# Moving the weighted one-hot construction of the dense expert build from the Vector engine to GpSimd, interleaved with the row gathers

A Trainium2 kernel in raw Bass, reviewed for correctness before it was run.

## The reference

~~~python
import jax, jax.numpy as jnp
from jax import lax
import numpy as np
D_MODEL = 1024
BATCH = 1
SEQ = 1024
DEPTH = 1
DEC_BATCH = 1
DEC_SEQ = 32
PAST_LEN = 1024
CHUNK = 64
D_MIX = D_MODEL
D_RET = D_MIX // 2
H_RET = 4
DK_RET = D_RET // H_RET
DV_RET = DK_RET
D_CONV = D_MIX - D_RET
CONV_W = 3
D_IN = 4 * D_RET + 3 * D_CONV
ROPE_THETA = 10000.0
RMS_EPS = 1e-6
PEER_HEADS = 8
N_KEYS = 128
N_EXPERTS = N_KEYS * N_KEYS
PEER_TOPK = 16
D_KEY = 256
D_KEY_HALF = D_KEY // 2
PEER_BLOCK = 256
kernel_name = "hybrid_retention_shortconv_peer_stream_step"
def rms_scale(x):
    xf = x.astype(jnp.float32)
    return xf * lax.rsqrt(jnp.mean(xf * xf, axis=-1, keepdims=True) + RMS_EPS)
def rmsnorm(x, g):
    return (rms_scale(x) * g.astype(jnp.float32)).astype(x.dtype)
def retention_log_decay():
    return np.log1p(-np.exp2(-5.0 - np.arange(H_RET))).astype(np.float32)
def rotary(x, pos):
    half = x.shape[-1] // 2
    inv = ROPE_THETA ** (-jnp.arange(half, dtype=jnp.float32) / half)
    ang = pos.astype(jnp.float32)[:, None] * inv[None, :]
    cos = jnp.cos(ang).astype(x.dtype)
    sin = jnp.sin(ang).astype(x.dtype)
    x1, x2 = x[..., :half], x[..., half:]
    return jnp.concatenate([x1 * cos - x2 * sin, x1 * sin + x2 * cos], axis=-1)
def retention_block(state, q, k, v):
    L = q.shape[2]
    lg = jnp.asarray(retention_log_decay())
    idx = jnp.arange(L, dtype=jnp.float32)
    dist = jnp.abs(idx[:, None] - idx[None, :])
    intra_decay = jnp.exp(lg[:, None, None] * dist).astype(q.dtype)
    q_decay = jnp.exp(lg[:, None] * (idx + 1.0)).astype(q.dtype)
    k_decay = jnp.exp(lg[:, None] * (L - 1.0 - idx)).astype(q.dtype)
    chunk_decay = jnp.exp(lg * L).astype(q.dtype)
    scores = jnp.einsum('bhid,bhjd->bhij', q, k) * intra_decay
    o = (jnp.einsum('bhij,bhje->bhie', scores, v)
         + jnp.einsum('bhid,bhde->bhie', q * q_decay[..., None], state))
    new_state = (chunk_decay[:, None, None] * state
                 + jnp.einsum('bhjd,bhje->bhde', k * k_decay[..., None], v))
    return o, new_state
def retention(state, q, k, v):
    B, H, L, _ = q.shape
    if L <= CHUNK:
        return retention_block(state, q, k, v)
    n = L // CHUNK
    def to_chunks(t):
        return jnp.moveaxis(t.reshape(B, H, n, CHUNK, t.shape[-1]), 2, 0)
    def step(s, qkv):
        o, s_new = retention_block(s, qkv[0], qkv[1], qkv[2])
        return s_new, o
    s_fin, o = lax.scan(step, state, (to_chunks(q), to_chunks(k), to_chunks(v)))
    o = jnp.moveaxis(o, 0, 2).reshape(B, H, L, v.shape[-1])
    return o, s_fin
def short_conv(buf, u, w):
    L = u.shape[1]
    ext = jnp.concatenate([buf.astype(u.dtype), u], axis=1)
    y = w[0] * ext[:, 0:L]
    for j in range(1, CONV_W):
        y = y + w[j] * ext[:, j:j + L]
    return y, ext[:, L:]
def peer(x, wq, keys1, keys2, u_tab, v_tab):
    shp = x.shape
    xt = x.reshape(-1, shp[-1])
    T = xt.shape[0]
    n_blk = -(-T // PEER_BLOCK)
    pad = n_blk * PEER_BLOCK - T
    xt = jnp.pad(xt, ((0, pad), (0, 0))).reshape(n_blk, PEER_BLOCK, shp[-1])
    def block(xb):
        q = (xb @ wq).reshape(PEER_BLOCK, PEER_HEADS, 2, D_KEY_HALF)
        s1 = jnp.einsum('thd,hnd->thn', q[:, :, 0], keys1)
        s2 = jnp.einsum('thd,hnd->thn', q[:, :, 1], keys2)
        v1, i1 = lax.top_k(s1, PEER_TOPK)
        v2, i2 = lax.top_k(s2, PEER_TOPK)
        cand = (v1[..., :, None] + v2[..., None, :]).reshape(PEER_BLOCK, PEER_HEADS, PEER_TOPK * PEER_TOPK)
        cidx = (i1[..., :, None] * N_KEYS + i2[..., None, :]).reshape(PEER_BLOCK, PEER_HEADS, PEER_TOPK * PEER_TOPK)
        top_s, sel = lax.top_k(cand, PEER_TOPK)
        eidx = jnp.take_along_axis(cidx, sel, axis=-1)
        gate = jax.nn.softmax(top_s.astype(jnp.float32), axis=-1).astype(xb.dtype)
        act = jax.nn.gelu(jnp.einsum('td,thkd->thk', xb, u_tab[eidx]))
        return jnp.einsum('thk,thkd->td', gate * act, v_tab[eidx])
    out = lax.map(block, xt)
    return out.reshape(-1, shp[-1])[:T].reshape(shp)
def layer(x, ret_state, conv_buf, pos0, g_mix, w_in, conv_w, w_out, g_ffn, wq, keys1, keys2, u_tab, v_tab):
    B, L, _ = x.shape
    h = rmsnorm(x, g_mix)
    proj = h @ w_in
    q, k, v, g, gb, gc, hc = jnp.split(
        proj, [D_RET, 2 * D_RET, 3 * D_RET, 4 * D_RET, 4 * D_RET + D_CONV, 4 * D_RET + 2 * D_CONV], axis=-1)
    def heads(t):
        return t.reshape(B, L, H_RET, -1).transpose(0, 2, 1, 3)
    pos = pos0 + jnp.arange(L, dtype=jnp.int32)
    q = rotary(heads(q), pos) * (DK_RET ** -0.5)
    k = rotary(heads(k), pos)
    o, ret_new = retention(ret_state, q, k, heads(v))
    o = rms_scale(o).astype(x.dtype)
    o = o.transpose(0, 2, 1, 3).reshape(B, L, D_RET) * jax.nn.silu(g)
    conv_y, conv_new = short_conv(conv_buf, gc * hc, conv_w)
    c = gb * conv_y
    x = x + jnp.concatenate([o, c], axis=-1) @ w_out
    x = x + peer(rmsnorm(x, g_ffn), wq, keys1, keys2, u_tab, v_tab)
    return x, ret_new, conv_new
def setup_inputs(seed: int = 0) -> dict:
    key = jax.random.key(seed)
    ks = jax.random.split(key, 16)
    nrm = jax.random.normal
    f32 = jnp.float32
    return {
        "x_prompt": nrm(ks[0], (BATCH, SEQ, D_MODEL), f32),
        "x_sample": nrm(ks[1], (DEC_BATCH, DEC_SEQ, D_MODEL), f32),
        "state_ret": nrm(ks[2], (DEPTH, DEC_BATCH, H_RET, DK_RET, DV_RET), f32),
        "state_conv": nrm(ks[3], (DEPTH, DEC_BATCH, CONV_W - 1, D_CONV), f32),
        "norm_mix_g": 1.0 + 0.02 * nrm(ks[4], (DEPTH, D_MODEL), f32),
        "w_in": nrm(ks[5], (DEPTH, D_MODEL, D_IN), f32) * D_MODEL ** -0.5,
        "conv_w": nrm(ks[6], (DEPTH, CONV_W, D_CONV), f32) * CONV_W ** -0.5,
        "w_out": nrm(ks[7], (DEPTH, D_MIX, D_MODEL), f32) * D_MIX ** -0.5,
        "norm_ffn_g": 1.0 + 0.02 * nrm(ks[8], (DEPTH, D_MODEL), f32),
        "peer_wq": nrm(ks[9], (DEPTH, D_MODEL, PEER_HEADS * D_KEY), f32) * D_MODEL ** -0.5,
        "peer_keys1": nrm(ks[10], (DEPTH, PEER_HEADS, N_KEYS, D_KEY_HALF), f32) * D_KEY_HALF ** -0.5,
        "peer_keys2": nrm(ks[11], (DEPTH, PEER_HEADS, N_KEYS, D_KEY_HALF), f32) * D_KEY_HALF ** -0.5,
        "peer_u": nrm(ks[12], (DEPTH, N_EXPERTS, D_MODEL), f32) * D_MODEL ** -0.5,
        "peer_v": nrm(ks[13], (DEPTH, N_EXPERTS, D_MODEL), f32) * PEER_HEADS ** -0.5,
        "norm_final_g": 1.0 + 0.02 * nrm(ks[14], (D_MODEL,), f32),
    }
def reference(x_prompt, x_sample, state_ret, state_conv, norm_mix_g, w_in, conv_w, w_out,
              norm_ffn_g, peer_wq, peer_keys1, peer_keys2, peer_u, peer_v, norm_final_g):
    yp, ys = x_prompt, x_sample
    bp = x_prompt.shape[0]
    rp_list, cp_list, rs_list, cs_list = [], [], [], []
    for l in range(DEPTH):
        w = (norm_mix_g[l], w_in[l], conv_w[l], w_out[l], norm_ffn_g[l],
             peer_wq[l], peer_keys1[l], peer_keys2[l], peer_u[l], peer_v[l])
        r0 = jnp.zeros((bp, H_RET, DK_RET, DV_RET), x_prompt.dtype)
        c0 = jnp.zeros((bp, CONV_W - 1, D_CONV), x_prompt.dtype)
        yp, rp, cp = layer(yp, r0, c0, 0, *w)
        ys, rs, cs = layer(ys, state_ret[l].astype(x_sample.dtype), state_conv[l], PAST_LEN, *w)
        rp_list.append(rp)
        cp_list.append(cp)
        rs_list.append(rs)
        cs_list.append(cs)
    y_prompt = rmsnorm(yp, norm_final_g)
    y_sample = rmsnorm(ys, norm_final_g)
    new_state_ret_prompt = jnp.stack(rp_list)
    new_state_conv_prompt = jnp.stack(cp_list)
    new_state_ret_sample = jnp.stack(rs_list)
    new_state_conv_sample = jnp.stack(cs_list)
    return (y_prompt, y_sample, new_state_ret_prompt, new_state_conv_prompt, new_state_ret_sample, new_state_conv_sample)
_drawn_inputs = setup_inputs
def setup_inputs(seed=0):
    import zlib
    import numpy as np
    out = dict(_drawn_inputs(seed))
    spreads = {}
    factors = {'norm_ffn_g': 2.89, 'norm_final_g': 2.874}
    for name, (base, spread) in spreads.items():
        noise = np.random.default_rng([zlib.crc32(name.encode()), seed]).standard_normal(out[name].shape)
        drawn = base * np.exp(spread * noise) if base else spread * noise
        out[name] = __import__('jax').numpy.asarray(drawn.astype(out[name].dtype))
    for name, factor in factors.items():
        out[name] = (out[name] * factor).astype(out[name].dtype)
    return out
~~~

## The kernel before

This version passed the check below.

Parts that the change does not touch are left out, as marked.

~~~python
from contextlib import ExitStack
import concourse.bass as bass
from concourse import mybir
F32 = mybir.dt.float32
I32 = mybir.dt.int32
U32 = mybir.dt.uint32
ALU = mybir.AluOpType
ACT = mybir.ActivationFunctionType
AX_X = mybir.AxisListType.X
P = 128
D = 1024
KC = D // P
SEQ = 1024
DEC = 32
TOK = SEQ + DEC
TILES = SEQ // P
SAMPLE = TILES
H = 4
RET = H * P
CH = (D - RET) // P
PH = 8
BLK = 2 * PH
NK = 128
TOPK = 16
STEPS = PH * TOPK
QUADS = P // DEC
TOTAL = TILES * STEPS + STEPS // QUADS
RING = 7
BUFFERS = 3
UNIT = 256
RET_UNITS = 4 * RET // UNIT
CONV_UNITS = 3 * CH
EPS = 1e-6
LOWEST = -3.0e38
GROUPS = [(0, 1), (2, 3, 4), (5, 6, 7, SAMPLE)]
FIRST = -2 * STEPS
LAST = TOTAL + 16
FIRST_USE = [FIRST + 24, 48, 365]
RET_EVERY = [4, 3, 3]
CONV_EVERY = [4, 4, 4]
MIX_AT = [FIRST + 60, 130, 460]
MIX_EVERY = 21
PASS_EVERY = 16
SECOND_RET = [-139, -118, -114, -110, -106, 0, 1, 3]
SECOND_CONV = [14, 20, 6, 9]
SECOND_CONV_EVERY = [1, 1, 1, 1]
LATER = (4, 6, 7, SAMPLE)
LATER_AT = {4: (374, 11), 6: (654, 16), 7: (775, 10), SAMPLE: (853, 13)}
KEPT = RET // P
FIRST_ROOT = -121
CONSTS_AT = -165
QUADS_AT = 7 * STEPS + 64
QUADS_IN = 0
QUADS_AT_V = 780
SPLIT = 2
DENSE = (1, 2, 3, 4, 5)
FULL = [t for t in range(TILES + 1) if t not in DENSE]
HALVES = 8
DENSE_FIRST = DENSE[0] * STEPS
DENSE_END = (DENSE[-1] + 1) * STEPS
ROW_SLOTS = RING + 2
GROUP4 = 4
GROUPS4 = P // GROUP4
BLOCK = 32
BLOCKS = P // BLOCK
PER_BLOCK = BLOCK // GROUP4
CHUNK = 4
CHUNKS = NK // CHUNK
UNITS = CHUNKS * len(DENSE) * 2
V_DEEP = 2
W_DEEP = 6
def build_at(t):
    return (t + 1) * STEPS + 1
def group4_at(t, q):
    return build_at(t) + 3 + ((q * 15) // 4 if t != DENSE[-1] else (q * 3) // 2)
BUILT = group4_at(DENSE[-1], GROUPS4) + 4
DENSE_AT = BUILT + 2
# ... lines 78 to 81 left out
RINGS = [(0, tuple(range(RING))), (DENSE_END, (0, 1, 2, 3, RING, RING + 1)),
# ... lines 83 to 86 left out
SLOTS = [slot_of(g) for g in range(TOTAL)]
# ... lines 88 to 91 left out
LANDINGS = [landing_of(g) for g in range(TOTAL)]
# ... lines 93 to 144 left out
TURNS = [(x_turn_at(t), t, "x") for t in range(TILES + 1)]
# ... lines 146 to 153 left out
PASSES = [(0, 0, (0,), -130, 4, 0), (0, 1, (0,), 2, 16, 0), (0, 2, (0,), 13, 3, 1), (0, 3, (0,), 20, 3, 1)]
# ... lines 155 to 158 left out
ON_CHIP = {n: p[1] for n, p in enumerate(PASSES) if p[2] == (0,) or p[2] == (1,) and p[1] in (2, 3)}
SCORED = {(2, 3, 4): [(2, 0), (4, 2), (3, 7)], (5, 6, 7, SAMPLE): [(5, 0), (7, 2), (SAMPLE, 4), (6, 7)],
          (0, 1): [(0, 0), (1, 7)], (0,): [(0, 0)], (1,): [(1, 0)]}
SCORES = [(h, t) for _, h, tiles, *_ in PASSES for t, _ in SCORED[tiles]]
# ... lines 163 to 171 left out
SECOND_FIRST = [n for n, p in enumerate(PASSES) if p[0] == 1][0]
LEFT_WQ = 6
# ... lines 174 to 189 left out
CHOICES = sorted(SCORES, key=lambda c: choose_at(*c))
PROMPT = [c for c in CHOICES[1:] if c[1] not in LATER]
# ... lines 192 to 223 left out
USES = [uses_of(j) for j in range(len(GROUPS))]
USES_BEFORE = [sum(len(u) for u in USES[:j]) for j in range(len(GROUPS) + 1)]
# ... lines 226 to 253 left out
KEPT_CONV = 4
STREAM = sorted(
# ... lines 256 to 262 left out
ITEM = {x[2:]: i for i, x in enumerate(STREAM)}
HELD = ITEM["wout", 1, 0]
# ... lines 265 to 269 left out
BUFFER = buffers()
# ... lines 271 to 286 left out
GATES = sorted(((t, first, last) for t in range(TILES + 1) for first, last in batches_of(t)),
# ... lines 288 to 292 left out
def layer_kernel(nc, xT, x, w_ret, w_conv, w_out, wq, keysT, uv, g_mix, g_ffn, g_fin, conv_par,
                 ret_state, cos_sin, decay_p, decay_s, edge_p, edge_s, block_decay, ident, sel, iota,
                 y, out_ret_p, out_ret_s, out_conv_p, out_conv_s):
    with ExitStack() as ctx:
        def sb(name, shape, dt=F32):
            return ctx.enter_context(nc.sbuf_tensor(name, shape, dt))
        def sem(name):
            return ctx.enter_context(nc.semaphore(name))
# ... lines 301 to 331 left out
        x1_kept = nc.dram_tensor("x1_kept", (len(DENSE), P, D), F32, kind="Internal").ap()
        w_spread = nc.dram_tensor("w_spread", (len(DENSE), CHUNKS, P, CHUNK * P), F32, kind="Internal").ap()
# ... lines 334 to 364 left out
        QW = D // QUADS
# ... lines 366 to 436 left out
        FIRST_PARTS = [(0, D // 2), (D // 2, 3 * D // 4), (3 * D // 4, D)]
# ... lines 438 to 447 left out
        expert_sum = ctx.enter_context(nc.psum_tensor("expert_sum", [P, D], F32))
        x1_ps = ctx.enter_context(nc.psum_tensor("x1_ps", [P, D], F32))
        tp = ctx.enter_context(nc.psum_tensor("tp", [P, 2, 512], F32))
        mm = ctx.enter_context(nc.psum_tensor("mm", [P, 2, 512], F32))
# ... lines 452 to 513 left out
        TAKEN = dict(act=act_took, dve=dve_took)
# ... lines 515 to 547 left out
        CONSTS = [
            (edge_p_sb[:, :, :], edge_p), (decay_p_sb[:, :, :], decay_p), (iota_sb[:, :], iota),
            (edge_s_sb[:, :, :], edge_s), (decay_s_sb[:, :, :], decay_s),
        ]
        def wait(eng, s, value):
            if value > 0:
                eng.wait_ge(s, value)
        def advance(programs, slot):
            for p in programs:
                while p[1] <= slot:
# ... lines 558 to 579 left out
        def _(sp):
# ... lines 581 to 719 left out
            def load_x(t):
# ... lines 721 to 727 left out
                elif t in (4, 7):
                    yield end_of(t - 4) + 2
                    sp.wait_ge(x1_saved, 16 * (t - 3 - DENSE[0] + 1))
                    sp.wait_ge(xn_ready, t - 2)
                    wait(sp, xn_placed, t - 4)
                else:
                    yield mix_at(SAMPLE) + 20
# ... lines 735 to 753 left out
            def save_x1(t):
                yield out_at(t) + 13
                sp.wait_ge(x1_ready, t + 1)
                wait(sp, x1_saved, 16 * DENSE.index(t))
                sp.dma_start(x1_kept[DENSE.index(t)], x1_of(t)).then_inc(x1_saved, 16)
            def store_spread(t):
                for b in range(BLOCKS):
                    yield group4_at(t, (b + 1) * PER_BLOCK) + 2
                    i = DENSE.index(t)
                    sp.wait_ge(w_copied, i * GROUPS4 + (b + 1) * PER_BLOCK)
                    sp.dma_start(w_spread[i, :, :, b * CHUNK * BLOCK:(b + 1) * CHUNK * BLOCK].rearrange("c p n -> p c n"),
                                 staging.rearrange("p (c n) -> p c n", c=CHUNKS)).then_inc(w_stored, 16)
# ... lines 766 to 773 left out
            def load_v():
                rows = uv.rearrange("(c i p) n -> c p i n", i=CHUNK, p=P)
                for c in range(CHUNKS):
# ... lines 777 to 779 left out
                    elif c == 1:
                        sp.wait_ge(w_stored, 16 * BLOCKS * len(DENSE))
                        sp.wait_ge(w_built, GROUPS4 * len(DENSE))
                    else:
                        sp.wait_ge(unit_done, (c - 1) * 2 * len(DENSE))
# ... lines 785 to 790 left out
                        sp.wait_ge(w_stored, 16 * BLOCKS * len(DENSE))
                        sp.wait_ge(queried, 2 * len(PASSES))
                        sp.wait_ge(chosen, pick(PH - 1, 6) + 1)
                    elif m >= W_DEEP:
                        sp.wait_ge(unit_done, 2 * (m - W_DEEP) + 2)
                    sp.dma_start(w_rows[m % W_DEEP], w_spread[i, c]).then_inc(w_in_rows[m % W_DEEP], 16)
            def store_sums():
                yield unit_at(UNITS) + 4
                for i, t in enumerate(DENSE):
                    sp.wait_ge(end_step, len(DENSE) + 3 + i)
                    sp.dma_start(y[t * P:(t + 1) * P, :], sums[i]).then_inc(end_out, 16)
            def store_y(t):
                n = rows_of(t)
                yield sum_root_at(t) + 5
                sp.wait_ge(y_ready, full_index(t) + 1)
                if t == SAMPLE:
                    for q in range(2):
                        store_quarter(sp, q)
                    return
                sp.dma_start(y[t * P:t * P + n, :], xn[0:n, t % 2, :]).then_inc(y_out[t], 16)
            def store_states():
                j = len(GROUPS) - 1
                yield out_at(SAMPLE)
                sp.wait_ge(tails_ready, 2 * CH)
                sp.dma_start(out_conv_p, new_tail[:, :, 0, :]).then_inc(tails_out, 16)
                sp.dma_start(out_conv_s, new_tail[:, :, 1, :]).then_inc(tails_out, 16)
                yield mix_at(SAMPLE) + 20
                sp.wait_ge(gated, TILES + 1)
                sp.dma_start(out_ret_p, state_p[:, :, :]).then_inc(state_out, 16)
                sp.dma_start(out_ret_s, state_s[:, :, :]).then_inc(state_out, 16)
            programs = started(load_first(), load_stream(), load_consts(), load_last(),
                               *[load_x_ahead(t) for t in range(2, TILES + 1)],
                               *[load_x(t) for t in range(TILES + 1)],
                               *[load_cs(t) for t in range(TILES + 1)], *[save_x1(t) for t in DENSE[:-1]],
                               *[store_spread(t) for t in DENSE], load_sums(), load_v(), load_spread(),
                               *[store_y(t) for t in FULL], store_sums(), store_states())
            for slot in range(FIRST, LAST + 1):
                advance(programs, slot)
            sp.wait_ge(state_out, 32)
            sp.wait_ge(tails_out, 32)
            for t in FULL:
                y_stored(sp, t)
            sp.wait_ge(end_out, 16 * len(DENSE))
        @block.gpsimd
        def _(pool):
            for g in range(TOTAL):
                t, k = tile_of(g)
                if t == SAMPLE:
                    if k == 0:
                        pool.wait_ge(quads_idx, QUADS)
                elif g == 0:
                    pool.wait_ge(best_first, 1)
                elif g == 1:
                    pool.wait_ge(chosen_first, 1)
                elif k % TOPK == (TOPK // 2 if t == 0 and k < TOPK else 0):
                    pool.wait_ge(chosen, pick(k // TOPK, t) + 1)
                whole, half = steps_before(g)
                if whole is not None:
                    pool.wait_ge(slot_free, full_before(whole) + 1)
                if half is not None:
                    pool.wait_ge(dotted, half + 1)
                if SLOTS[g] == 4 and g > DENSE_END:
                    pool.wait_ge(w_stored, 16 * BLOCKS * len(DENSE))
                if whole is None and half is None:
                    if g >= RING:
                        pool.wait_ge(wout_done, SAMPLE + 3)
                    else:
                        pool.wait_ge(projected, use_at(0, "ret", g, 1) + 1)
                if is_dense(g):
                    pool.indirect_dma_start(half_row_of(g), None, uv.rearrange("n (h d) -> (n h) d", h=2),
                                            bass.IndirectOffsetOnAxis(ap=idx[:, t % 5, k:k + 1], axis=0)
                                            ).then_inc(landed[LANDINGS[g]], 16)
                    continue
                late = g - (TOTAL - SPLIT)
                if late >= 0:
                    pool.wait_ge(split_idx, 4)
                    pool.indirect_dma_start(row_of(g)[:, 0:D], None, uv.rearrange("n (h d) -> (n h) d", h=2),
                                            bass.IndirectOffsetOnAxis(ap=split_rows[:, 0, late:late + 1], axis=0)
                                            ).then_inc(landed[SLOTS[g]], 16)
                    if late:
                        for i in range(2):
                            pool.indirect_dma_start(row_of(g - 1)[:, D + i * D // 2:D + (i + 1) * D // 2], None,
                                                    uv.rearrange("n (q d) -> (n q) d", q=4),
                                                    bass.IndirectOffsetOnAxis(ap=part_rows[:, i:i + 1], axis=0)
                                                    ).then_inc(last_v_in[i], 16)
                        pool.indirect_dma_start(row_of(g)[:, D:], None, uv.rearrange("n (h d) -> (n h) d", h=2),
                                                bass.IndirectOffsetOnAxis(ap=split_rows[:, 1, late:late + 1], axis=0)
                                                ).then_inc(last_v_in[2], 16)
                    continue
                rows = idx[:, QUADS_IN if t == SAMPLE else t % 5, k:k + 1]
                pool.indirect_dma_start(row_of(g), None, uv,
                                        bass.IndirectOffsetOnAxis(ap=rows, axis=0)).then_inc(landed[SLOTS[g]], 16)
        @block.scalar
        def _(act):
# ... lines 885 to 887 left out
            def norm(t):
# ... lines 889 to 891 left out
                x_loaded(act, t)
                wait(act, x1_ready, (0, 1, GROUPS[2][0])[group_of(t)])
                if r == 0:
                    act.wait_ge(root_table, 1)
                else:
                    wait(act, x_scaled, 2 * GROUPS[group_of(t)][0])
                act.activation(squares_of(t)[0:n, :], x_of(t)[0:n, :], ACT.Square,
                               accum_out=stat[0:n, root:root + 1]).then_inc(x_squared, 1)
# ... lines 900 to 903 left out
            def projection(j):
                for q, (kind, unit, t, slot) in enumerate(USES[j]):
# ... lines 906 to 922 left out
                    if unit in (0, 4):
                        wait(act, x1_ready, GROUPS[j][0])
                        if t == SAMPLE and unit:
                            act.wait_ge(x1_saved, 16 * (3 - DENSE[0] + 1))
# ... lines 927 to 935 left out
            def retention(t):
# ... lines 937 to 940 left out
                if scores_before(at):
                    act.wait_ge(first_keyed, 2)
                    wait(act, keyed, scores_before(at) - 1)
                act.activation(qT[0:n, :], vg_of(t)[0:n, RET:], ACT.Tanh, scale=0.5).then_inc(tanh_done, 1)
                yield at + 5
# ... lines 946 to 1005 left out
            def queries():
                for m, (j, h, tiles, *_) in enumerate(PASSES):
# ... lines 1008 to 1016 left out
                    act.wait_ge(first_keyed, 2)
                    wait(act, keyed, score(h, tiles[0]) - 1)
                    if w <= 2 * P:
                        act.activation(qT[:, :].rearrange("p (s c) -> p s c", s=2)[:, :, 0:w],
# ... lines 1021 to 1025 left out
            def score_copies():
                for c, (h, t) in enumerate(SCORES):
# ... lines 1028 to 1032 left out
                    if t not in LATER:
                        wait(act, scores_read, prompt(h, t))
                    scored = tp[0:n, c % 2, 0:2 * NK].rearrange("p (s k) -> p s k", s=2)
                    if PASSES[pass_of(h, t)][2] == (0,):
# ... lines 1037 to 1058 left out
            def finish(t):
# ... lines 1060 to 1084 left out
                act.activation(stat[0:n, 6:7], stat[0:n, 6:7], ACT.Sqrt, bias=eps_sb[0:n, :],
                               scale=1.0 / D).then_inc(sum_squared, 1)
            def build(t):
                i, r = DENSE.index(t), DENSE.index(t) * GROUPS4
                yield build_at(t)
                act.wait_ge(dotted, end_of(t))
                act.activation(tile_dots[:, t % 2, :], tile_dots[:, t % 2, :], ACT.Gelu_apprx_tanh).then_inc(tile_gelu, 1)
                yield build_at(t) + 2
                act.wait_ge(w_turned, i + 1)
                bank = build_bank(t, 0)
                act.activation(turned_w[:, 0, :], bank[:, 0:P], ACT.Copy, scale=-1.0).then_inc(w_turned_copied, 1)
                act.activation(turned_w[:, 1:3, :], bank[:, P:3 * P].rearrange("p (s c) -> p s c", s=2),
                               ACT.Copy).then_inc(w_turned_copied, 1)
                if i == 0:
                    act.wait_ge(wide_iota, NK // TOPK + 1)
                    act.wait_ge(slot_free, STEPS)
                for q in range(GROUPS4 + 1):
                    yield group4_at(t, q)
                    if q < GROUPS4:
                        wait(act, w_built, r + q)
                        if q == 0:
                            act.wait_ge(w_turned_copied, 2 * i + 2)
                        for k in range(GROUP4):
                            at = GROUP4 * q + k
                            act.activation(hot_1[:, k, :], iota_sb2[:, :], ACT.Abs,
                                           bias=turned_w[:, 0, at:at + 1]).then_inc(hot_1_steps, 1)
                        act.wait_ge(hot_1_steps, (GROUP4 + 1) * (r + q) + GROUP4)
                        act.activation(hot_1, hot_1, ACT.Relu, bias=one_sb[:, :],
                                       scale=-1.0).then_inc(hot_1_steps, 1)
                    if q:
                        p = q - 1
                        act.wait_ge(w_built, r + p + 1)
                        if p % PER_BLOCK == 0:
                            wait(act, w_stored, 16 * (i * BLOCKS + p // PER_BLOCK))
                        first = GROUP4 * (p % PER_BLOCK)
                        act.activation(staging.rearrange("p (c t i) -> p t c i", c=CHUNKS, t=BLOCK)[:, first:first + GROUP4, :, :],
# ... lines 1121 to 1179 left out
        def _(pe):
# ... lines 1181 to 1271 left out
            def retention(t):
# ... lines 1273 to 1277 left out
                scores_left_tp(scores_before(at))
                wait(pe, xnT_copied, 2 * turns_before(at))
                pe.wait_ge(rotated, r + 1)
                for i in range(2):
# ... lines 1282 to 1287 left out
                pe.wait_ge(qkT_copied, 2 * r + 2)
                wait(pe, query_copied, copies_before(at))
                for h in range(H):
                    ins = pe.matmul(mm[0:n, 0, h * P:h * P + n], qkT[:, H + h, 0:n], qkT[:, h, 0:n],
# ... lines 1292 to 1315 left out
            def out(t):
                n, r, j = rows_of(t), t, group_of(t)
                at = out_at(t)
                for k in range(KC):
                    yield at + k
                    if k == 0:
                        pe.wait_ge(gatedT_copied, r + 1)
                        pe.wait_ge(dve_took, taken_all(j)[1])
                        wait(pe, x1_ready, r)
                        wait(pe, y_ready, sums_before_out(t))
                    lhsT = gatedT_of(t)[:, k, 0:n] if k < H else conv_out[:, k - H, column(t):column(t) + n]
                    for i in range(2):
# ... lines 1328 to 1370 left out
            def turn_round(c):
# ... lines 1372 to 1377 left out
                if of == "xn":
                    pe.wait_ge(xn_ready, t + 1)
                wait(pe, xnT_copied, 2 * c)
                scores_left_tp(scores_before(slot))
                retained = [t0 for t0 in range(TILES + 1) if mix_at(t0) + 15 <= slot]
# ... lines 1383 to 1424 left out
            def scores_left_tp(n):
                if n:
                    pe.wait_ge(first_read, 2)
                wait(pe, keyed_copied, n - 1)
            def scoring():
                for c, (h, t) in enumerate(SCORES):
# ... lines 1431 to 1457 left out
            def back(t):
# ... lines 1459 to 1468 left out
                if t > DENSE[-1]:
                    pe.wait_ge(w_copied, GROUPS4 * len(DENSE))
                wait(pe, y_ready, full_index(t))
                for c in range(KC):
                    ins = pe.transpose(x1_ps[:, c * P:(c + 1) * P], sum_T[t][:, c, :], ident_sb[:, :])
# ... lines 1474 to 1480 left out
            def rstd_row():
                yield first_use_at(0) + 2 * RET_EVERY[0] - 1
                pe.wait_ge(x_scaled, 2)
                pe.matmul(x1_ps[:, 0:P], ones, rstd_diag, start=True, stop=True).then_inc(first_row, 1)
            def build(t):
                i, r = DENSE.index(t), DENSE.index(t) * GROUPS4
                yield build_at(t) + 1
                wait(pe, w_copied, r)
                if i == 0:
                    pe.wait_ge(sum_copied, 1)
# ... lines 1491 to 1496 left out
                pe.transpose(bank[:, P:2 * P], halves_f[:, 1, :], ident_sb[:, :])
                pe.transpose(bank[:, 2 * P:3 * P], tile_dots[:, t % 2, :], ident_sb[:, :]).then_inc(w_turned, 1)
                for q in range(GROUPS4):
                    yield group4_at(t, q)
                    if q == 0:
                        pe.wait_ge(w_turned_copied, 2 * i + 2)
                    pe.wait_ge(hot_1_steps, (GROUP4 + 1) * (r + q + 1))
                    pe.wait_ge(hot_2_ready, GROUP4 * (r + q + 1))
                    wait(pe, w_copied, r + q - 1)
                    for k in range(GROUP4):
                        ins = pe.matmul(build_bank(t, q)[:, k * NK:(k + 1) * NK], hot_2[:, k, :],
                                        hot_1[:, k, :], start=True, stop=True)
                    ins.then_inc(w_built, 1)
            def dense():
                for n in range(UNITS):
# ... lines 1512 to 1519 left out
                    if h == 0:
                        pe.wait_ge(w_in_rows[m % W_DEEP], w_in_rows_from[m % W_DEEP] + 16 * (m // W_DEEP + 1))
                    wait(pe, unit_added, n - 1)
                    spread_w = w_rows[m % W_DEEP].rearrange("p (t i) -> p t i", i=CHUNK)
                    for k in range(CHUNK):
# ... lines 1525 to 1535 left out
            for g in range(TOTAL):
# ... lines 1537 to 1541 left out
                if k == 0:
# ... lines 1543 to 1548 left out
                    if t < SAMPLE:
                        wait(pe, sum_copied, full_index(t))
                        if t > DENSE[-1]:
                            pe.wait_ge(w_copied, GROUPS4 * (len(DENSE) - 1))
                    if t == SAMPLE:
                        pe.wait_ge(query_copied, copied(len(PASSES) - 1))
# ... lines 1555 to 1584 left out
        def _(dve):
# ... lines 1586 to 1593 left out
            op(dve.memset(new_tail[:, :, 0, :], 0.0))
            dve.memset(one_sb[:, :], 1.0).then_inc(wide_iota, 1)
            def norm(t):
                n, r, j, c = rows_of(t), t, group_of(t), x_turn(t)
# ... lines 1598 to 1627 left out
                for i in range(2):
                    yield x_turn_at(t) + (3 if j == 2 else 2) + i
                    wait(dve, projected, USES_BEFORE[j])
                    if j > 1:
                        dve.wait_ge(queried, 2 * passes_before(first_use_at(j)))
# ... lines 1633 to 1687 left out
            def retention(t):
# ... lines 1689 to 1704 left out
                dve.wait_ge(act_took, taken(j, use_at(j, "ret", 3, t))[1])
                wait(dve, queried, 2 * passes_before(at))
                wait(dve, gatedT_ready, r)
                settle()
                op(dve.tensor_tensor(rot[0:n], qk, bc(cs[0:n, 0, :], 1, 2 * H), ALU.mult))
# ... lines 1710 to 1808 left out
            def first_choice():
# ... lines 1810 to 1838 left out
                op(dve.tensor_tensor(few_hot.rearrange("p (a b) -> p a b", b=half), bc(iota_sb[:, 0:half], 1, 2 * half),
                                     bc(half_f[:, 0:half, :].rearrange("p k s -> p (k s)"), 2, half), ALU.is_equal))
                settle()
                few4 = few_hot.rearrange("p (k s b) -> p k s b", k=half, s=2)
# ... lines 1843 to 1847 left out
                for s in range(2):
                    values, scored, rest = top_v[:, s, :], tp[:, s, 0:NK], left[:, s * NK:(s + 1) * NK]
                    dve.match_replace(rest, values[:, 0:8], scored, LOWEST).then_inc(first_read, 1)
                    dve.wait_ge(first_read, s + 1)
# ... lines 1852 to 1856 left out
                op(dve.tensor_tensor(pairs, bc(top_v[:, 0, :], 2, TOPK), bc(top_v[:, 1, :], 1, TOPK), ALU.add))
                op(dve.tensor_single_scalar(top_f[:, 0, :], top_i[:, 0, :], float(NK), ALU.mult))
                op(dve.tensor_copy(top_f[:, 1, :], top_i[:, 1, :]))
                settle()
# ... lines 1861 to 1872 left out
                op(dve.tensor_tensor(flat.rearrange("p (a b) -> p a b", b=TOPK), bc(iota_sb[:, :], 1, 2 * half),
                                     bc(half_f[:, part, :].rearrange("p k s -> p (k s)"), 2, TOPK), ALU.is_equal))
                settle()
                hot4 = flat.rearrange("p (k s b) -> p k s b", k=half, s=2)
# ... lines 1877 to 1883 left out
            def choices():
                for h, t in CHOICES[1:]:
                        n, c, at = rows_of(t), score(h, t), choose_at(h, t)
                        tv, ti, tf, bv, bi = top_v[0:n], top_i[0:n], top_f[0:n], best_v[0:n], best_i[0:n]
                        for s in range(2):
                            yield at + s
                            if s == 0:
                                dve.wait_ge(keyed_copied, c)
                            best16(tv[:, s, :], ti[:, s, :], scores_of(t, h)[0:n, s, :], left[0:n, s * NK:(s + 1) * NK],
                                   prompt(h, t) + 1 if s and t not in LATER else None)
                        yield at + 2
                        settle()
                        op(dve.tensor_tensor(pairs[0:n], bc(tv[:, 0, :], 2, TOPK), bc(tv[:, 1, :], 1, TOPK), ALU.add))
                        op(dve.tensor_single_scalar(tf[:, 0, :], ti[:, 0, :], float(NK), ALU.mult))
                        op(dve.tensor_copy(tf[:, 1, :], ti[:, 1, :]))
                        settle()
# ... lines 1900 to 1914 left out
                        op(dve.tensor_tensor(hot3, bc(iota_sb[0:n, :], 1, 2 * TOPK),
                                             bc(half_f[0:n].rearrange("p k s -> p (k s)"), 2, TOPK), ALU.is_equal))
                        settle()
                        yield at + 5
# ... lines 1919 to 1934 left out
                    settle()
                    op(dve.reciprocal(reduced[0:n, 1, 0:heads], reduced[0:n, 0, 0:heads]))
                    settle()
                    dve.tensor_tensor(g, g, bc(reduced[0:n, 1, 0:heads], 2, TOPK), ALU.mult).then_inc(gate_ready, 1)
            def quads():
                yield QUADS_AT
                dve.wait_ge(queried, 2 * len(PASSES))
                dve.memset(spread[:, :, 0:96], 0.0).then_inc(last_zeroed, 1)
                dve.memset(spread[:, :, P:], 0.0).then_inc(last_zeroed, 1)
                steps = STEPS // QUADS
                dve.wait_ge(chosen, PH * (TILES + 1))
                dve.wait_ge(gate_ready, len(GATES))
                for q in range(QUADS):
                    rows, cols = slice(q * DEC, (q + 1) * DEC), slice(q * steps, (q + 1) * steps)
                    dve.tensor_copy(idx[rows, QUADS_IN, 0:steps], idx[0:DEC, SAMPLE % 5, cols]).then_inc(quads_idx, 1)
                    dve.tensor_copy(gate[rows, QUADS_IN, 0:steps], gate[0:DEC, SAMPLE % 5, cols]).then_inc(quads_gate, 1)
                dve.wait_ge(quads_idx, QUADS)
                for h in range(2):
                    dve.tensor_scalar(split_rows[:, h, :], idx[:, QUADS_IN, steps - SPLIT:steps], 2.0, float(h),
                                      ALU.mult, ALU.add).then_inc(split_idx, 1)
                for i in range(2):
                    dve.tensor_scalar(part_rows[:, i:i + 1], idx[:, QUADS_IN, steps - SPLIT:steps - SPLIT + 1], 4.0,
                                      float(2 + i), ALU.mult, ALU.add).then_inc(split_idx, 1)
            def build(t):
                i, r = DENSE.index(t), DENSE.index(t) * GROUPS4
                yield build_at(t)
                if i == 0:
                    dve.wait_ge(consts_in, 16 * len(CONSTS))
                    for c in range(NK // TOPK):
                        dve.tensor_scalar(iota_sb2[:, c * TOPK:(c + 1) * TOPK], iota_sb[:, :], float(c * TOPK), None,
                                          ALU.add).then_inc(wide_iota, 1)
                    dve.wait_ge(slot_free, STEPS)
                    dve.wait_ge(wide_iota, NK // TOPK + 1)
                wait(dve, w_built, r)
                dve.wait_ge(chosen, pick(PH - 1, t) + 1)
                op(dve.tensor_single_scalar(halves_i[:, 0, :], idx[:, t % 5, :], 8, ALU.logical_shift_right))
                op(dve.tensor_scalar(halves_i[:, 1, :], idx[:, t % 5, :], 1, NK - 1, ALU.logical_shift_right,
                                     ALU.bitwise_and))
                settle()
                for s in range(2):
                    dve.tensor_copy(halves_f[:, s, :], halves_i[:, s, :]).then_inc(tile_turnable, 1)
                dve.wait_ge(tile_gelu, i + 1)
                dve.wait_ge(gate_ready, gates_ready(t, PH - 1))
                dve.tensor_tensor(tile_dots[:, t % 2, :], tile_dots[:, t % 2, :], gate[:, t % 5, :],
                                  ALU.mult).then_inc(tile_turnable, 1)
                for q in range(GROUPS4):
                    yield group4_at(t, q)
                    if q == 0:
                        dve.wait_ge(w_turned_copied, 2 * i + 2)
                        dve.wait_ge(w_turned, i + 1)
                    wait(dve, w_built, r + q)
                    for k in range(GROUP4):
                        at = GROUP4 * q + k
                        dve.tensor_scalar(hot_2[:, k, :], iota_sb2[:, :], turned_w[:, 1, at:at + 1],
                                          turned_w[:, 2, at:at + 1], ALU.is_equal, ALU.mult).then_inc(hot_2_ready, 1)
            def dense():
                for n in range(UNITS):
                    m, h = divmod(n, 2)
                    c, i = divmod(m, len(DENSE))
                    yield unit_at(n) + 1
                    dve.wait_ge(unit_done, n + 1)
                    if n == 0:
                        dve.wait_ge(sums_in, 16 * (len(DENSE) - 1))
                    if c:
                        dve.wait_ge(unit_added, n - 2 * len(DENSE) + 1)
                    half = sums[i][:, h * 512:(h + 1) * 512]
                    dve.tensor_tensor(half, half, tp[:, n % 2, :], ALU.add).then_inc(unit_added, 1)
            def end_sums():
                yield unit_at(UNITS) + 3
                dve.wait_ge(end_step, len(DENSE) + 1)
                dve.reciprocal(end_stat[:, 1, :], end_stat[:, 0, :]).then_inc(end_step, 1)
                dve.wait_ge(end_step, len(DENSE) + 2)
                for i in range(len(DENSE)):
                    dve.scalar_tensor_tensor(sums[i], sums[i], end_stat[:, 1, i:i + 1], g_fin_sb[:, :],
                                             ALU.mult, ALU.mult).then_inc(end_step, 1)
            def finish(t):
                n = rows_of(t)
                yield sum_root_at(t) + 2
                dve.wait_ge(sum_squared, 2 * full_index(t) + 2)
                if t == SAMPLE:
                    dve.reciprocal(stat[:, 7:8], stat[:, 7:8]).then_inc(sum_stat, 1)
                    dve.wait_ge(sum_stat, full_index(t) + 1)
                    dve.scalar_tensor_tensor(y_last, last_bank, stat[:, 7:8], g_fin_last,
                                             ALU.mult, ALU.mult).then_inc(y_ready, 1)
                    return
                dve.reciprocal(stat[0:n, 7:8], stat[0:n, 6:7]).then_inc(sum_stat, 1)
                dve.wait_ge(sum_stat, full_index(t) + 1)
                if t == 0:
                    dve.wait_ge(g_fin_in, 16)
                dve.scalar_tensor_tensor(xn[0:n, t % 2, :], x1_ps[0:n, :], stat[0:n, 7:8], g_fin_sb[0:n, :],
                                         ALU.mult, ALU.mult).then_inc(y_ready, 1)
            programs = started(*[finish(t) for t in FULL], *[build(t) for t in DENSE], dense(), end_sums(),
                               *[place_xn(t) for t in range(2, TILES)],
                               *[norm(t) for t in range(TILES + 1)], *[conv(j) for j in range(len(GROUPS))],
                               *[stage(t) for t in range(TILES + 1) for stage in (retention, out)],
                               first_choice(), choices(), gates(), quads())
            for slot in range(FIRST, 0):
                advance(programs, slot)
            for g in range(TOTAL):
                t, k = tile_of(g)
# ... lines 2035 to 2041 left out
                if is_dense(g):
# ... lines 2043 to 2046 left out
                    dve.tensor_tensor_reduce(u, u, xn[:, t % 2, :], 1.0, 0.0, ALU.mult, ALU.add,
                                             tile_dots[:, t % 2, k:k + 1]).then_inc(dotted, 1)
                    advance(programs, g)
                    continue
                dve.wait_ge(landed[SLOTS[g]], 16 * (lap_of(g) + 1))
                u = row_of(g)[:, 0:D]
                dve.tensor_tensor_reduce(u, u, xn[:, t % 2, :], 1.0, 0.0, ALU.mult, ALU.add,
                                         dots[:, SLOTS[g]:SLOTS[g] + 1]).then_inc(dotted, 1)
                advance(programs, g)
            for slot in range(TOTAL, LAST + 1):
                advance(programs, slot)
_OUTS = [("y", (TOK, D)), ("ret_p", (P, H, P)), ("ret_s", (P, H, P)), ("conv_p", (P, CH, 2)), ("conv_s", (P, CH, 2))]
def constants():
# ... lines 2060 to 2078 left out
    sel = np.tile(np.eye(DEC, dtype=f), (QUADS, 1))
    iota = np.tile(np.arange(TOPK, dtype=f), (P, 1))
    return dict(cos_sin=cos_sin, decay_p=dp, decay_s=ds, edge_p=ep, edge_s=es, ident=eye, sel=sel, iota=iota), (cp, cs)
def kernel(x_prompt, x_sample, state_ret, state_conv, norm_mix_g, w_in, conv_w, w_out, norm_ffn_g, peer_wq,
# ... lines 2083 to 2092 left out
    w_conv = b_c_h.transpose(3, 2, 1, 0, 4).reshape(3 * CH, P, KC * P)
    keys = np.stack([a(peer_keys1)[0], a(peer_keys2)[0]], 1).reshape(BLK, NK, P)
    def by_channel(v):
        return v.reshape(-1, CH, P).transpose(2, 1, 0)
# ... lines 2097 to 2112 left out
    for name, v in data.items():
        v = np.ascontiguousarray(v)
        arrays[f"in_{name}"] = v
        aps[name] = nc.dram_tensor(f"in_{name}", v.shape, mybir.dt.from_np(v.dtype), kind="ExternalInput").ap()
    outs = [nc.dram_tensor(f"out_{n}", s, F32, kind="ExternalOutput").ap() for n, s in _OUTS]
# ... lines 2118 to 2128 left out
~~~

## The change

The dense tiles build a spread weight matrix from products of two one-hot factors, `hot_1` and `hot_2`. The change takes the 128 `tensor_scalar` operations per tile that make `hot_2` off the busy Vector queue and gives them to GpSimd, which otherwise only issues gathers. GpSimd runs them as a slot program inside its gather loop. The program is offset by `HALVES` slots because the gather queue runs that far ahead of the dot products.

~~~diff
--- before.py
+++ after.py
@@ -832,9 +832,23 @@
                 y_stored(sp, t)
             sp.wait_ge(end_out, 16 * len(DENSE))
         @block.gpsimd
         def _(pool):
+            def build(t):
+                i, r = DENSE.index(t), DENSE.index(t) * GROUPS4
+                for q in range(GROUPS4):
+                    yield group4_at(t, q) + HALVES
+                    if q == 0:
+                        pool.wait_ge(w_turned_copied, 2 * i + 2)
+                        pool.wait_ge(wide_iota, NK // TOPK + 1)
+                    wait(pool, w_built, r + q)
+                    for k in range(GROUP4):
+                        at = GROUP4 * q + k
+                        pool.tensor_scalar(hot_2[:, k, :], iota_sb2[:, :], turned_w[:, 1, at:at + 1],
+                                           turned_w[:, 2, at:at + 1], ALU.is_equal, ALU.mult).then_inc(hot_2_ready, 1)
+            programs = started(*[build(t) for t in DENSE])
             for g in range(TOTAL):
+                advance(programs, g)
                 t, k = tile_of(g)
                 if t == SAMPLE:
                     if k == 0:
                         pool.wait_ge(quads_idx, QUADS)
@@ -1976,18 +1990,8 @@
                 dve.wait_ge(tile_gelu, i + 1)
                 dve.wait_ge(gate_ready, gates_ready(t, PH - 1))
                 dve.tensor_tensor(tile_dots[:, t % 2, :], tile_dots[:, t % 2, :], gate[:, t % 5, :],
                                   ALU.mult).then_inc(tile_turnable, 1)
-                for q in range(GROUPS4):
-                    yield group4_at(t, q)
-                    if q == 0:
-                        dve.wait_ge(w_turned_copied, 2 * i + 2)
-                        dve.wait_ge(w_turned, i + 1)
-                    wait(dve, w_built, r + q)
-                    for k in range(GROUP4):
-                        at = GROUP4 * q + k
-                        dve.tensor_scalar(hot_2[:, k, :], iota_sb2[:, :], turned_w[:, 1, at:at + 1],
-                                          turned_w[:, 2, at:at + 1], ALU.is_equal, ALU.mult).then_inc(hot_2_ready, 1)
             def dense():
                 for n in range(UNITS):
                     m, h = divmod(n, 2)
                     c, i = divmod(m, len(DENSE))
~~~

## The check

The check is the build for the chip, then a run in the instruction-level simulator with its race detector on. The run must end, and the outputs must be finite and agree with the reference within bounds. The ways it can end:

A. it passes
B. a data race: two accesses to the same memory (SBUF, PSUM or DRAM) that nothing orders, a PSUM bank conflict among them
C. a semaphore race: a wait that different increments can meet, or an increment or clear that is not ordered with a wait and can change what the wait sees
D. deadlock or hang: instructions wait on each other for ever, whether the build finds the cycle, the simulator stops, or the run times out
E. NaN or inf turns up in an output or on the way
F. wrong values: finite, but they differ from the reference by more than the check allows
G. a read of memory that was never written or still holds another tile's data, or an access out of bounds
H. the build refuses the kernel: no space, an operand or instruction that the hardware rules do not allow, or a check of the builder such as low-precision accumulation
I. the chip stops the program with an error

## The review, before the run

**Ordering of the moved data**

- `hot_2`: Pool writes it and PE reads it. PE waits `hot_2_ready >= GROUP4 * (r + q + 1)`, and Pool adds four per group, so the counts match over 5 × 32 groups. Reuse is guarded by `wait(pool, w_built, r + q)`, which at `q == 0` also covers the previous tile's last group.
- `turned_w`: ACT writes it in two instructions, and Pool waits `w_turned_copied >= 2 * i + 2`. The next tile's overwrite follows `w_turned`, which follows `tile_turnable`. DVE raises that only after `wait(dve, w_built, r)`, so Pool's reads are finished.
- `iota_sb2`: eight DVE writes plus the `one_sb` memset give nine increments, and Pool waits `NK // TOPK + 1` = 9.
- First use of the memory under `hot_2`: DVE's `slot_free >= STEPS` wait still precedes `tile_turnable`, and Pool is behind that chain.
- `tile_dots[:, t % 2, :]`: DVE lost its wait on `w_turned`. It next writes that half at g = (t+2)·128. Pool's last group of tile t is placed at build_at(t)+3+116+8 = (t+2)·128, before that gather. The `landed` wait therefore inherits the order. This is thin but closed.
- Operands: `hot_2`, `iota_sb2` and `turned_w` are matmul operands, iota copies or ACT-evacuated data in SBUF. The Trainium skill's PSUM page bars GpSimd from PSUM, and nothing here appears to break that. The arithmetic is the same `is_equal` then `mult`.

**Progress through the slots**

DVE made group q at slot `group4_at(t, q)`, the slot at which PE consumes it. Pool now makes it before gather `group4_at(t, q) + HALVES`, eight gathers later. Every earlier gather must be issued first, so none of them may depend on work that PE does after it blocks on `hot_2_ready`.

For t = 1..4 the groups fall in dense tiles 2..5. Gathers there go through `half_row_of(g)` and are released by `dotted`, which DVE raises. With eight half rows, gather s+7 needs dot s−1. DVE no longer waits per group, so this path advances. For t = 4, q = 31 the Pool slot is 760 + 8 = 768, still before the first full gather.

For t = 5 the groups fall in tile 6, which is in `FULL`:

- `build_at(5)` = 6·128 + 1 = 769 and `group4_at(5, 0)` = 772, so Pool's program yields 780.
- From `DENSE_END` = 768 the ring is `(0, 1, 2, 3, RING, RING + 1)`, six slots. The next ring can hardly start this early, because slot 4 is returned only after all `w_stored`.
- Gather 779 takes the slot of step 773, since (779−768) % 6 = (773−768) % 6 = 5. It waits `slot_free >= full_before(773) + 1` = 134.
- `slot_free` reports that the whole row, V half included, has been consumed, which should be PE's expert accumulation. PE reaches step 773 only after its programs for slot 772.
- At slot 772 PE's build waits `hot_2_ready >= 4 * 129`, which Pool supplies only after gather 779.

The cycle is Pool gather 779 → PE step 773 → PE build group 0 of tile 5 → Pool program at 780 → after gather 779. ACT does not break it: at slot 773 it waits `w_built >= 129`, from the same blocked matmul. If PE advances programs before its step, the cycle closes at gather 778. An offset of eight suits eight half rows; six full slots allow at most six ahead of PE.

The least trusted place is `yield group4_at(t, q) + HALVES` for t = `DENSE[-1]`. The remaining doubt is the omitted PE main loop: a shifted slot numbering there could rescue it, but DVE's visible loop uses `advance(programs, g)` after step g.

Chances: A 5%, B 4%, C 2%, D 83%, E 1%, F 1%, G 1%, H 2%, I 1%.

Forecast: D

## The result

The version deadlocked.

~~~text
DeadlockException: Deadlock detected!
simulate(): machine quiescent with 17 timeline(s) still parked — deadlock:
  core 0 I-16253: parked on SemWait { wait: SyncWait { sync_type: semaphore, id: 230, ant_name: Some("hot_2_ready"), wait_mode: sem_ge_imm, wait_value: Some(516), wait_reg: None }, receive_overhead_ns: 12 }
  core 0 I-25846: parked on SemWait { wait: SyncWait { sync_type: semaphore, id: 220, ant_name: Some("landed7"), wait_mode: sem_ge_imm, wait_value: Some(1312), wait_reg: None }, receive_overhead_ns: 7 }
  core 0 I-25847: parked on DeviceAcquire { device: Engine { engine: DVE, component: WAIT_STAGE }, role: OTHER, parts: DeviceParts { mask: 65535, mode: 0 } }
  core 0 I-25849: parked on DeviceAcquire { device: Engine { engine: DVE, component: WAIT_STAGE }, role: OTHER, parts: DeviceParts { mask: 65535, mode: 0 } }
  core 0 I-25850: parked on DeviceAcquire { device: Engine { engine: DVE, component: WAIT_STAGE }, role: OTHER, parts: DeviceParts { mask: 65535, mode: 0 } }
  core 0 I-25852: parked on DeviceAcquire { device: Engine { engine: DVE, component: WAIT_STAGE }, role: OTHER, parts: DeviceParts { mask: 65535, mode: 0 } }
  core 0 I-25854: parked on DeviceAcquire { device: Engine { engine: DVE, component: WAIT_STAGE }, role: OTHER, parts: DeviceParts { mask: 65535, mode: 0 } }
  core 0 I-25856: parked on DeviceAcquire { device: Engine { engine: DVE, component: WAIT_STAGE }, role: OTHER, parts: DeviceParts { mask: 65535, mode: 0 } }
  core 0 I-28957: parked on DeviceAcquire { device: Engine { engine: DVE, component: WAIT_STAGE }, role: OTHER, parts: DeviceParts { mask: 65535, mode: 0 } }
  core 0 I-343: parked on SemWait { wait: SyncWait { sync_type: semaphore, id: 232, ant_name: Some("w_copied"), wait_mode: sem_ge_imm, wait_value: Some(136), wait_reg: None }, receive_overhead_ns: 0 }
  core 0 I-4589: parked on SemWait { wait: SyncWait { sync_type: semaphore, id: 238, ant_name: Some("slot_free"), wait_mode: sem_ge_imm, wait_value: Some(133), wait_reg: None }, receive_overhead_ns: 8 }
  core 0 I-8799: parked on SemWait { wait: SyncWait { sync_type: semaphore, id: 231, ant_name: Some("w_built"), wait_mode: sem_ge_imm, wait_value: Some(129), wait_reg: None }, receive_overhead_ns: 8 }
  core 0 I-8800: parked on DeviceAcquire { device: Engine { engine: Activation, component: WAIT_STAGE }, role: OTHER, parts: DeviceParts { mask: 65535, mode: 0 } }
  core 0 I-8801: parked on DeviceAcquire { device: Engine { engine: Activation, component: WAIT_STAGE }, role: OTHER, parts: DeviceParts { mask: 65535, mode: 0 } }
[cut]
~~~

## The repair

A later version passed the same check. Against the failing version:

~~~diff
--- before.py
+++ after.py
@@ -830,19 +830,19 @@
             sp.wait_ge(tails_out, 32)
             for t in FULL:
                 y_stored(sp, t)
             sp.wait_ge(end_out, 16 * len(DENSE))
         @block.gpsimd
         def _(pool):
             def build(t):
                 i, r = DENSE.index(t), DENSE.index(t) * GROUPS4
                 for q in range(GROUPS4):
-                    yield group4_at(t, q) + HALVES
+                    yield group4_at(t, q) + 5
                     if q == 0:
                         pool.wait_ge(w_turned_copied, 2 * i + 2)
                         pool.wait_ge(wide_iota, NK // TOPK + 1)
                     wait(pool, w_built, r + q)
                     for k in range(GROUP4):
                         at = GROUP4 * q + k
                         pool.tensor_scalar(hot_2[:, k, :], iota_sb2[:, :], turned_w[:, 1, at:at + 1],
                                            turned_w[:, 2, at:at + 1], ALU.is_equal, ALU.mult).then_inc(hot_2_ready, 1)
             programs = started(*[build(t) for t in DENSE])
~~~

## Why

**The lines at fault.** Pool's new program places group q of tile t by `yield group4_at(t, q) + HALVES`, with `HALVES = 8`. PE consumes the same group at `group4_at(t, q)`. For tile 5, `build_at(5)` = 6·128 + 1 = 769 and `group4_at(5, 0)` = 772, so Pool makes group 0 at slot 780. `advance(programs, g)` stands at the top of Pool's loop, so gathers 778 and 779 come before that work in Pool's code.

Tile 6 is in `FULL`. From `DENSE_END` = 768 the ring is `(0, 1, 2, 3, RING, RING + 1)`, which is six slots. Step 772 is the fifth entry, slot 7. Gather 778 takes the same entry and must wait until step 772 has released it.

**Waiters and holders, in code order.**

- Pool is parked on `slot_free` with `Some(133)`. Tile 0 has 128 full steps and steps 768 to 771 add four, so 132 full steps precede step 772. `full_before(whole) + 1` = 133 therefore names step 772, and the waiter is gather 778. The ops that raise `hot_2_ready` past 512 stand two gathers later in Pool's stream.
- PE is parked on `hot_2_ready` with `Some(516)`. This is `GROUP4 * (r + q + 1)` with r = 128 and q = 0, that is 4 × 129. `slot_free` has not reached 133, so the release of step 772 stands behind this wait in PE's stream.

Pool waits for PE to release step 772. PE waits for Pool to write group 0. Each engine has the other's work behind its own wait.

**The other parked waits shown are consequences.**

- ACT waits `w_built` 129, which PE's blocked matmuls would raise.
- SP waits `w_copied` 136 = 4·32 + 8, the first `store_spread(5)` block.
- DVE waits on `landed7`. This fits gather 778, which by the ring also takes slot 7.

Tiles 1 to 4 got through, because PE's waits up to 512 were met before it reached 516. Their groups run while Pool gathers half rows of dense tiles, which `dotted` releases. DVE no longer waits per group there.

**The repair.** The only changed line is `yield group4_at(t, q) + 5`. Group 0 of tile 5 moves to slot 777, after gather 776 and before gather 777. Gather 776 needs step 770, which PE finishes before slot 772. Pool therefore reaches the group without needing anything behind PE's wait.

The same count holds for each later group while the ring has six slots. A group at slot S is preceded by gathers up to S + 4, which need at most step S − 2.

No wait is dropped or weakened. `wait(pool, w_built, r + q)` still guards reuse of `hot_2`, and the repaired version passes the same check. It cures the cycle rather than hiding it. No other line of the kernel differs, so moving the ops to Pool was not itself the fault.

**What is not settled.** By this count an offset of six would also be free of this cycle, since gather S + 5 needs step S − 1, while seven would close it. Neither was run. `full_before`, `steps_before`, the third ring and PE's main loop are left out above; that PE raises `slot_free` is inferred from the row's use, and that PE's build precedes the release of step 772 is inferred from the two parked values. The message lists 14 of its 17 timelines.

## On a chip

Yes, by the code the same two waits can never be met on a chip, so the kernel would hang and the execute would time out; this was not run on one. The Trainium skill's page "Debugging Trainium Hangs" names an unsatisfiable set of semaphore waits as a cause of kernel hangs. The skill's page on TensorE says that only LDWEIGHTS is pulled ahead while matmuls stay in order, so PE's reorder window offers no way out.

## The review in hindsight

The review was right about both the letter and the place. The deciding step was to compare the offset of eight with two different ring sizes: "An offset of eight suits eight half rows; six full slots allow at most six ahead of PE." It had noticed that only tile 5's groups fall among full rows, and worked out 772, 780 and the wait for 516, the value that the tool printed. The ACT wait of 129 also came out as stated.

The main chain was one step off. It led with gather 779 and a `slot_free` wait of 134, and gave gather 778 only as a condition: "If PE advances programs before its step, the cycle closes at gather 778." The run shows 133, which fits that condition. PE's loop is left out above, so the review could not have settled that by reading, and either case closes the cycle.

## What to carry to other kernels

When work moves onto an engine whose in-order queue runs ahead of the consumer, count how many entries stand before the moved work and what each needs in order to be released. Where the blocked consumer is what releases the ring, check the lead against the smallest such ring in force at any slot where the program runs, not against the ring of the phase for which the constant is named. Check the last trip of the loop separately where its schedule falls into another phase, as tile 5 did here after four tiles had gone through.
